# A change to a kernel

A Trainium2 kernel in Tile. Each change is traced through the code before it is run; then its result is given, and at the end why.

## The inputs

From the reference program:

~~~python
D_MODEL = 1024
BATCH = 1
SEQ = 512
DEPTH = 2
GRID_W = 64
CTX_LEN = 256
HEAD_DIM = 128
N_Q_HEADS = 8
N_KV_HEADS = 2
Q_PER_KV = N_Q_HEADS // N_KV_HEADS
ATTN_WIDTH = N_Q_HEADS * HEAD_DIM
KV_WIDTH = N_KV_HEADS * HEAD_DIM
ROPE_THETA = 10000.0
ROPE_AXIS_DIM = HEAD_DIM // 2
ROPE_FREQS = ROPE_AXIS_DIM // 2
Q_BLOCK = 128
SC_WIDTH = D_MODEL
SC_KERNEL = 3
CF_WIDTH = D_MODEL
CF_KERNEL = 31
N_BRANCHES = 3
D_FF = 4 * D_MODEL
NORM_EPS = 1e-6
LN_EPS = 1e-5
OFF_Q = 0
OFF_K = OFF_Q + ATTN_WIDTH
OFF_V = OFF_K + KV_WIDTH
OFF_SC = OFF_V + KV_WIDTH
OFF_CF = OFF_SC + 3 * SC_WIDTH
OFF_GATE = OFF_CF + 2 * CF_WIDTH
D_IN = OFF_GATE + N_BRANCHES * D_MODEL
kernel_name = "hybrid_gated_attn_shortconv_conformer_dit"
_first_inputs = setup_inputs
~~~

The reference program's inputs, by name, type and shape:

~~~text
x: float32 [1, 512, 1024]
c: float32 [1, 1024]
ctx: float32 [1, 256, 1024]
c_ctx: float32 [1024]
w_mod: float32 [2, 1024, 6144]
b_mod: float32 [2, 6144]
g_norm1: float32 [2, 1024]
g_norm2: float32 [2, 1024]
w_in: float32 [2, 1024, 9728]
q_gain: float32 [2, 128]
k_gain: float32 [2, 128]
w_attn_out: float32 [2, 1024, 1024]
w_sc_conv: float32 [2, 3, 1024]
w_sc_out: float32 [2, 1024, 1024]
w_cf_conv: float32 [2, 31, 1024]
b_cf_conv: float32 [2, 1024]
g_cf_ln: float32 [2, 1024]
b_cf_ln: float32 [2, 1024]
w_cf_out: float32 [2, 1024, 1024]
b_cf_out: float32 [2, 1024]
w_o: float32 [2, 1024, 1024]
w_mlp_in: float32 [2, 1024, 4096]
w_mlp_out: float32 [2, 4096, 1024]
g_final: float32 [1024]
~~~

## The kernel

This version passes the check below. Parts that the changes do not touch are left out, as marked.

~~~python
from contextlib import ExitStack
import concourse.bass as bass
import concourse.tile as tile
from concourse import mybir
F32 = mybir.dt.float32
F32R = mybir.dt.float32r
AF = mybir.ActivationFunctionType
ALU = mybir.AluOpType
AX = mybir.AxisListType
PSUM = bass.MemoryType.PSUM
DRAM = bass.MemoryType.DRAM
P = 128
D = 1024
KT = D // P
TL = 512
TC = 256
T = TL + TC
NB_L = TL // P
NB_C = TC // P
NB = NB_L + NB_C
DEPTH = 2
N_FF = 32
FF_CHUNK = 8
K_CF = 31
PAD = K_CF // 2
OFF_K, OFF_V, OFF_SC = 1024, 1280, 1536
OFF_CF, OFF_GATE = 4608, 6656
EPS = 1e-6
LN_EPS = 1e-5
N_A, N_X = 36, 12
N_RAW, N_SPLIT = 4, 4
LEAD = 6
TAPS = 4
Q_GAP = 2
MOD_LATE = 3
P_DVE = ()
CTX_FROM = 4
CTX_STEP = 2
V_LATE = 2
W_O_STEP = 5
N_IN_STEP = 2
def run_all(*gs):
    for g in gs:
        for _ in g:
            pass
class Backbone:
    def __init__(self, ctx, tc, ins, out):
        self.tc, self.nc, self.i, self.out = tc, tc.nc, ins, out
        self.const = ctx.enter_context(tc.tile_pool(name="const", bufs=1))
        self.act = ctx.enter_context(tc.tile_pool(name="act", bufs=1))
        self.small = ctx.enter_context(tc.tile_pool(name="small", bufs=1))
        self.psa = ctx.enter_context(tc.tile_pool(name="psa", bufs=2, space=PSUM))
        self.phase = None
        self.psum_phase(4, 0)
        self.dram = ctx.enter_context(tc.tile_pool(name="dram", bufs=1, space=DRAM))
        self.bg = []
        self.lo_engine = tc.nc.vector
        self.n = 0
    def A(self, cols=T, dt=F32):
        return self.act.tile([P, cols], dt, name="ta", tag="A", bufs=N_A)
    def W(self, tag, bufs, shape, dt=F32):
        return self.act.tile([P] + shape, dt, name=tag, tag=tag, bufs=bufs)
    def X(self, cols=D, dt=F32):
        return self.act.tile([P] + (cols if isinstance(cols, list) else [cols]), dt, name="tx", tag="X", bufs=N_X)
    def st(self, cols=8):
        return self.small.tile([P, cols], F32, name="st", tag="st", bufs=24)
    def PA(self):
        return self.psa.tile([P, 1024], F32, name="pa", tag="pa")
    def PB(self):
        return self.psb.tile([P, 512], F32, name="pb", tag="pb")
    def PV(self):
        return self.psv.tile([P, 1024], F32, name="pv", tag="pv")
    def psum_phase(self, n_b, n_v):
        if self.phase is not None:
            self.phase.close()
        self.phase = ExitStack()
        self.psb = self.phase.enter_context(self.tc.tile_pool(name="psb", bufs=n_b, space=PSUM))
        if n_v:
            self.psv = self.phase.enter_context(self.tc.tile_pool(name="psv", bufs=n_v, space=PSUM))
    def spill(self, shape):
        self.n += 1
        return self.dram.tile(shape, F32, name=f"spill{self.n}")
    def step(self, n=1):
        for _ in range(n):
            for g in list(self.bg):
                if next(g, None) is None:
                    self.bg.remove(g)
    def drain(self, g):
        while g in self.bg:
            if next(g, None) is None:
                self.bg.remove(g)
    def unit(self, src, shape):
        return self.halves(self.load(src, shape), shape)
    def load(self, src, shape):
        nc = self.nc
        raw = self.W("wraw", N_RAW, shape)
        if isinstance(src, list):
            for k, part in enumerate(src):
                nc.sync.dma_start(out=raw[:, k].rearrange("p (s c) -> p s c", s=2), in_=part)
        else:
            nc.sync.dma_start(out=raw, in_=src)
        return raw
    def halves(self, raw, shape):
        nc = self.nc
        hi = self.W("whi", N_SPLIT, shape, F32R)
        nc.scalar.copy(hi, raw)
        lo = self.W("wlo", N_SPLIT, shape, F32R)
        self.lo_engine.tensor_tensor(lo, raw, hi.bitcast(F32), op=ALU.subtract)
        return hi, lo
    def w_cols(self, w, c0):
        return self.unit(w[:, c0:c0 + P].rearrange("(k p) c -> p k c", p=P), [KT, P])
    def w_rows(self, w, r0, c0, cols):
        per = 1024 // cols
        got = []
        for u in range(KT // per):
            r = r0 + u * per * P
            hi, lo = self.unit(w[r:r + per * P, c0:c0 + cols].rearrange("(k p) c -> p k c", p=P), [per, cols])
            got += [(hi[:, k], lo[:, k]) for k in range(per)]
        return got
    def split(self, src, hi, lo, eng=None, act=True):
        nc = self.nc
        if act:
            nc.scalar.copy(hi, src)
        else:
            nc.vector.tensor_copy(hi, src)
        (eng or nc.gpsimd).tensor_tensor(lo, src, hi.bitcast(F32), op=ALU.subtract)
    def mm3(self, ps, ah, al, bh, bl, start, stop):
        nc = self.nc
        nc.tensor.matmul(ps, ah, bh, start=start, stop=False)
        nc.tensor.matmul(ps, al, bh, start=False, stop=False)
        nc.tensor.matmul(ps, ah, bl, start=False, stop=stop)
    def gemm_fm(self, w, c0, act, segs):
        ws = self.w_cols(w, c0)
        ps = self.PA()
        self.fm(ps, ws, act, segs)
        self.step()
        return ps
    def fm(self, ps, ws, act, segs):
        for s, e in segs:
            for k in range(KT):
                self.mm3(ps[:, s:e], ws[0][:, k], ws[1][:, k], act[k][0][:, s:e], act[k][1][:, s:e],
                         k == 0, k == KT - 1)
    def gemm_tm(self, ps, ws, act, b):
        c = slice(b * P, (b + 1) * P)
        for k in range(KT):
            self.mm3(ps, act[k][0][:, c], act[k][1][:, c], ws[k][0], ws[k][1], k == 0, k == KT - 1)
    def setup(self):
        nc, i, c = self.nc, self.i, self.const
        self.ident = c.tile([P, P], F32, name="ident")
        nc.sync.dma_start(out=self.ident, in_=i["ident"])
        self.nhalf = c.tile([P, 8], F32, name="nhalf")
        nc.gpsimd.memset(self.nhalf, -0.5)
        rows = self.X(P)
        nc.sync.dma_start(out=rows[0:KT], in_=i["c"][0].rearrange("(k p) -> k p", p=P))
        nc.sync.dma_start(out=rows[KT:2 * KT], in_=i["c_ctx"].rearrange("(k p) -> k p", p=P))
        ps = self.PB()
        nc.tensor.transpose(ps[:, 0:2 * KT], rows[0:2 * KT], self.ident[0:2 * KT, 0:2 * KT])
        sg = self.st(2 * KT)
        nc.scalar.activation(sg, ps[:, 0:2 * KT], AF.Sigmoid)
        self.cs = c.tile([P, KT, 32], F32, name="cs")
        nc.vector.memset(self.cs, 0.0)
        for r in range(2):
            nc.vector.tensor_tensor(self.cs[:, :, r:r + 1], ps[:, r * KT:(r + 1) * KT][:, :, None],
                                    sg[:, r * KT:(r + 1) * KT][:, :, None], op=ALU.mult)
        self.ones = c.tile([P, 2, 32], F32, name="ones")
        nc.gpsimd.memset(self.ones, 0.0)
        for b in range(2):
            nc.gpsimd.memset(self.ones[:, b, b:b + 1], 1.0)
        self.mc = [c.tile([P, 2, 48], F32, name=f"mc{l}") for l in range(DEPTH)]
        self.cols = {}
        self.scale = [c.tile([P, 2, 2, KT], F32, name=f"scale{l}") for l in range(DEPTH)]
        self.gates = {}
        self.sums = {}
    def setup_cols(self, l):
        nc, i = self.nc, self.i
        names = ["g_norm1", "g_norm2", "b_cf_conv", "g_cf_ln", "b_cf_ln", "b_cf_out"]
        self.cols[l] = self.small.tile([P, 336], F32, name="cols", tag="cols", bufs=1)
        rows = self.X(P)
        nc.scalar.dma_start(out=rows[72:88], in_=i["b_mod"][l, 0:2 * D].rearrange("(k p) -> k p", p=P))
        for n, name in enumerate(names):
            nc.scalar.dma_start(out=rows[n * KT:(n + 1) * KT], in_=i[name][l].rearrange("(k p) -> k p", p=P))
        nc.scalar.dma_start(out=rows[48:72], in_=i["w_sc_conv"][l].rearrange("t (k p) -> (t k) p", p=P))
        yield True
        wc = i["w_cf_conv"][l].rearrange("t (k p) -> (t k) p", p=P)
# ... lines 185 to 188 left out
        for parts in (((rows, 88, 0),), ((ra, 124, 88), (rb, 124, 212))):
            ps = self.PA() if l == 0 else self.PB()
            for r, n, o in parts:
                nc.tensor.transpose(ps[:, o:o + n], r[0:n], self.ident[0:n, 0:n])
            c0, c1 = parts[0][2], o + n
            nc.vector.tensor_copy(self.cols[l][:, c0:c1], ps[:, c0:c1])
            yield True
        self.col = {name: (lambda k, n=n, l=l: self.cols[l][:, n * KT + k:n * KT + k + 1])
                    for n, name in enumerate(names)}
        self.col["sc"] = lambda t, k, l=l: self.cols[l][:, 48 + t * KT + k:49 + t * KT + k]
        self.col["cf"] = lambda t, k, l=l: self.cols[l][:, 88 + t * KT + k:89 + t * KT + k]
    def first_modulation(self, q):
        nc, i = self.nc, self.i
        raws = []
        for k in range(KT):
            raw = self.A(512)
            src = i["w_mod"][0, k * P:(k + 1) * P, 0:2 * D].rearrange("p (s c) -> p s c", s=2)
            nc.sync.dma_start(out=raw.rearrange("p (s c) -> p s c", s=2), in_=src[:, :, q * 256:(q + 1) * 256])
            raws.append(raw)
        yield True
        pa = self.PA()
        for k in range(KT):
            g = k % 4
            nc.tensor.matmul(pa[32 * g:32 * g + 32, 0:512], self.cs[:, k], raws[k], start=k < 4, stop=k >= KT - 4)
        del raws, raw
        rows = self.A(512)
        nc.vector.tensor_copy(rows, pa[:, 0:512])
        yield True
        for j in range(4):
            nc.tensor.transpose(pa[:, 512 + j * P:512 + (j + 1) * P], rows[:, j * P:(j + 1) * P], self.ident)
        parts = pa[:, 512:1024].rearrange("p (s k g c) -> p s k c g", s=2, k=2, g=4)
        o = slice(2 * q, 2 * q + 2)
        for s in range(2):
            to = self.mc[0][:, :, s * KT:(s + 1) * KT][:, :, o].rearrange("p b k -> p k b")
            nc.vector.tensor_reduce(out=to, in_=parts[:, s, :, 0:2], axis=AX.X, op=ALU.add)
            bias = self.cols[0][:, 72 + s * KT:72 + (s + 1) * KT][:, o]
            nc.vector.tensor_tensor(to, to, bias[:, :, None].broadcast_to([P, 2, 2]), op=ALU.add)
        nc.vector.scalar_tensor_tensor(self.scale[0][:, 0, :, o].rearrange("p b k -> p k b"), to, 1.0,
                                       self.cols[0][:, o][:, :, None].broadcast_to([P, 2, 2]),
                                       op0=ALU.add, op1=ALU.mult)
        yield True
    def bias_rows(self, l, r):
        nc = self.nc
        mrow = self.small.tile([P, 512], F32, name="mrow", tag="mrow", bufs=1)
        nc.gpsimd.memset(mrow, 0.0)
        for g in range(4):
            c0 = r * 2048 + g * 512
            nc.sync.dma_start(out=mrow[32 * g:32 * g + 2],
                              in_=self.i["b_mod"][l:l + 1, c0:c0 + 512].broadcast_to([2, 512]))
        return mrow
    def modulation_apart(self, l, r, nb):
        nc, i = self.nc, self.i
        mrow = self.bias_rows(l, r)
        for h in range(2):
            c0 = r * 2048 + h * 1024
            acc = [self.X() for _ in range(nb)]
            for k in range(KT):
                raw = self.W("wraw", N_RAW, [1024])
                nc.sync.dma_start(out=raw, in_=i["w_mod"][l, k * P:(k + 1) * P, c0:c0 + 1024])
                for b in range(nb):
                    c = self.cs[:, k, b:b + 1]
                    if k == 0:
                        nc.scalar.activation(acc[b], raw, AF.Copy, scale=c)
                    else:
                        nc.vector.scalar_tensor_tensor(acc[b], raw, c, acc[b], op0=ALU.mult, op1=ALU.add)
                yield True
            yield True
            yield True
            ps = self.PB()
            for b in range(nb):
                for g in range(2):
                    at = 32 * (2 * h + g)
                    nc.tensor.matmul(ps[at:at + 32], self.ones[:, b], acc[b][:, g * 512:(g + 1) * 512],
                                     start=b == 0, stop=b == nb - 1)
            o = slice(64 * h, 64 * h + 64)
            nc.vector.tensor_tensor(mrow[o], ps[o], mrow[o], op=ALU.add)
            del acc
        yield from self.modulation_out(l, r, mrow)
    def modulation_out(self, l, r, mrow):
        nc = self.nc
        if r > 0:
            self.gates[l, r] = self.spill([2, D])
            for h in range(2):
                row = 32 * (h if r == 1 else 2 + h)
                nc.sync.dma_start(out=self.gates[l, r][:, h * 512:(h + 1) * 512], in_=mrow[row:row + 2])
        for _ in range(MOD_LATE):
            yield True
        pt = self.PB()
        for j in range(4):
            nc.tensor.transpose(pt[:, j * P:(j + 1) * P], mrow[:, j * P:(j + 1) * P], self.ident)
        for b in range(2):
            nc.vector.tensor_copy(
                self.mc[l][:, b, r * 16:(r + 1) * 16].rearrange("p (g j) -> p j g", j=4),
                pt.rearrange("p (j g c) -> p j g c", j=4, c=32)[:, :, :, b])
        yield True
    def norm_scale(self, l, which):
        nc = self.nc
        for b in range(2):
            c0 = 8 if which == 0 else 32
            nc.vector.scalar_tensor_tensor(self.scale[l][:, which, b], self.mc[l][:, b, c0:c0 + 8], 1.0,
                                           self.cols[l][:, which * KT:(which + 1) * KT], op0=ALU.add, op1=ALU.mult)
    def gate_rows(self, l, r, nb):
        got = []
        for b in range(nb):
            t = self.small.tile([P, D], F32, name="gt", tag="gt", bufs=2)
            self.nc.sync.dma_start(out=t, in_=self.gates[l, r][b:b + 1, :].broadcast_to([P, D]))
            got.append(t)
        return got
    def rstd(self, ss, n, mul, add):
        nc = self.nc
        m, r = self.st(), self.st()
        nc.gpsimd.tensor_scalar(out=m[:, 0:n], in0=ss, scalar1=mul, scalar2=add, op0=ALU.mult, op1=ALU.add)
        nc.gpsimd.tensor_tensor(r[:, 0:n], m[:, 0:n], self.nhalf[:, 0:n], op=ALU.pow)
        return r[:, 0:n]
    def half_square(self, b, x, h):
        nc = self.nc
        o = slice(h * 512, (h + 1) * 512)
        ss = self.sums.pop(b, None)
        at = 0 if ss is None else 2
        if at == 0:
            ss = self.sums[b] = self.st()
        nc.scalar.activation(self.A(512), x[:, o], AF.Square, accum_out=ss[:, at:at + 1])
        if at == 0:
            nc.gpsimd.tensor_scalar(out=ss[:, 1:2], in0=ss[:, 0:1], scalar1=1.0, scalar2=D * EPS,
                                    op0=ALU.mult, op1=ALU.add)
            return None
        nc.gpsimd.tensor_scalar(out=ss[:, 3:4], in0=ss[:, 2:3], scalar1=ss[:, 1:2], scalar2=1.0 / D,
                                op0=ALU.add, op1=ALU.mult)
        nc.gpsimd.tensor_tensor(ss[:, 4:5], ss[:, 3:4], self.nhalf[:, 0:1], op=ALU.pow)
        return ss[:, 4:5]
    def modulate(self, l, which, b, xns, c0, hs, wide=False):
        nc = self.nc
        n = len(xns) * P
        for j in range(KT):
            if wide and j % (1024 // n) == 0:
                pa = self.PA()
            at = j % (1024 // n) * n
            ps = pa[:, at:at + n] if wide else self.PB()
            for q, xn in enumerate(xns):
                nc.tensor.transpose(ps[:, q * P:(q + 1) * P], xn[:, j * P:(j + 1) * P], self.ident)
            a = self.scale[l][:, which, b, j:j + 1]
            s0 = 0 if which == 0 else 24
            sh = self.mc[l][:, b, s0 + j:s0 + j + 1]
            hi, lo = hs[j]
            nc.scalar.activation(hi[:, c0:c0 + n], ps[:, 0:n], AF.Identity, bias=sh, scale=a)
            h = self.A(512)
            if j % 2:
                nc.scalar.activation(h[:, 0:n], ps[:, 0:n], AF.Identity, bias=sh, scale=a)
            else:
                nc.vector.tensor_scalar(out=h[:, 0:n], in0=ps[:, 0:n], scalar1=a, scalar2=sh, op0=ALU.mult, op1=ALU.add)
            nc.vector.tensor_tensor(lo[:, c0:c0 + n], h[:, 0:n], hi[:, c0:c0 + n].bitcast(F32), op=ALU.subtract)
            yield True
    def new_pairs(self, n=KT, cols=T):
        return [(self.A(cols, F32R), self.A(cols, F32R)) for _ in range(n)]
    def qk_gemm(self, ws, hs, p):
        nc = self.nc
        ps = self.PB()
        for b in range(2):
            self.gemm_tm(ps[:, b * 256:(b + 1) * 256], ws, hs, 2 * p + b)
        return ps
    def rotary_in(self, l):
        nc, i = self.nc, self.i
        gains, ropes = [], []
        for name in ("k_gain", "q_gain"):
            g = self.small.tile([P, P], F32, name="gain", tag="gain", bufs=2)
            nc.sync.dma_start(out=g, in_=i[name][l:l + 1, :].broadcast_to([P, P]))
            gains.append(g)
        for g in gains:
            rope = self.X(D)
            nc.sync.dma_start(out=rope, in_=i["rope"])
            ropes.append(rope)
        self.tables = gains, ropes
    def rotary(self):
        nc = self.nc
        for g, rope in zip(*self.tables):
            nc.vector.tensor_tensor(rope.rearrange("p (q d) -> p q d", d=P), rope.rearrange("p (q d) -> p q d", d=P),
                                    g[:, None, :].broadcast_to([P, 8, P]), op=ALU.mult)
    def w_qk(self, w, u):
        src = w[u * 256:(u + 1) * 256, 0:2 * D].rearrange("(k p) (s c) -> p k s c", p=P, s=2)
        return self.load([src[:, k, :, 0:256] for k in range(2)], [2, 512])
    def qk_halves(self, raw):
        hi, lo = self.halves(raw, [2, 512])
        return [(hi[:, k], lo[:, k]) for k in range(2)]
    def qk_gemm_all(self, ws, hs, coming):
        nc = self.nc
        ps = [self.PB() for _ in range(NB_L)]
        for k in range(KT):
            next(coming, None)
            for b in range(NB_L):
                c = slice(b * P, (b + 1) * P)
                self.mm3(ps[b], hs[k][0][:, c], hs[k][1][:, c], ws[k][0], ws[k][1], k == 0, k == KT - 1)
        return self.qk_out(ps[0:2]), self.qk_out(ps[2:4])
    def qk_out(self, ps, both=True):
        nc = self.nc
        tk, tq = self.X(512), self.X(512) if both else None
        for b in range(2):
            nc.scalar.copy(tk[:, b * 256:(b + 1) * 256], ps[b][:, 256:512])
            if both:
                nc.vector.tensor_copy(tq[:, b * 256:(b + 1) * 256], ps[b][:, 0:256])
        return tk, tq
    def qk_pair(self, ps, p, gain, rope, apart=False):
        nc = self.nc
        t, t2 = self.X(512) if apart else ps, self.X(512)
# ... lines 392 to 409 left out
    def to_heads(self, t, p, dst):
        nc = self.nc
        ps = self.PB()
        for h in range(2):
            for b in range(2):
                nc.tensor.transpose(ps[:, (2 * h + b) * P:(2 * h + b + 1) * P],
                                    t[:, (2 * b + h) * P:(2 * b + h + 1) * P], self.ident)
        for h in range(2):
            hi, lo = dst[h]
            o = slice(2 * p * P, (2 * p + 2) * P)
            self.split(ps[:, h * 256:(h + 1) * 256], hi[:, o], lo[:, o], eng=nc.vector)
    def attention(self, l, hs, full, coming):
        nc, i = self.nc, self.i
        w = i["w_in"][l]
        heads = []
        def later(keep):
            while len(heads) > keep:
                self.to_heads(*heads.pop(0))
        def key(t, p):
            t, ss = self.qk_pair(t, p, gains[0], ropes[0])
            r = self.rstd(ss[:, 0:4], 4, 1.0 / P, EPS)
            for q in range(4):
                nc.gpsimd.tensor_scalar(out=t[:, q * P:(q + 1) * P], in0=t[:, q * P:(q + 1) * P],
                                        scalar1=r[:, q:q + 1], scalar2=1.0, op0=ALU.mult, op1=ALU.mult)
            heads.append((t, p, kt))
        def query(g, t, p, apart=False):
            qt, qr = qs[g]
            t, ss = self.qk_pair(t, p, gains[1], ropes[1], apart)
            m = self.st()
            nc.gpsimd.tensor_scalar(out=m[:, 0:4], in0=ss[:, 0:4], scalar1=1.0, scalar2=P * EPS,
                                    op0=ALU.mult, op1=ALU.add)
            nc.gpsimd.tensor_tensor(qr[:, 2 * p:2 * p + 2].rearrange("p b h -> p (b h)"), m[:, 0:4],
                                    self.nhalf[:, 0:4], op=ALU.pow)
            heads.append((t, p, qt))
        def new_queries(g):
            qs[g] = self.new_pairs(2), self.small.tile([P, NB, 2], F32, name="qr", tag="qr", bufs=3)
        qs, probs = {}, {}
        ws = []
        coming = coming(ws)
# ... lines 449 to 451 left out
        gains, ropes = self.tables
        for p, (tk, tq) in enumerate(pairs):
            key(tk, p)
            query(0, tq, p)
        pa = self.PA()
        ps = [pa[:, 0:512], pa[:, 512:1024]]
        o = slice(0 if full else 256, 512)
        for k in range(KT):
            next(coming, None)
            for b in range(2):
                c = slice((NB_L + b) * P, (NB_L + b + 1) * P)
                self.mm3(ps[b][:, o], hs[k][0][:, c], hs[k][1][:, c], ws[k][0][:, o], ws[k][1][:, o],
                         k == 0, k == KT - 1)
        tk, tq = self.qk_out(ps, full)
        key(tk, 2)
        if full:
            query(0, tq, 2)
        vt = self.new_pairs(2)
        def v_heads():
            ws = self.w_rows(w, 0, OFF_V, 256)
            for p in range(3):
                ps = self.PB()
                for b in range(2):
                    blk = 2 * p + b
                    self.gemm_tm(ps[:, b * 256:(b + 1) * 256], ws, hs, blk)
                    hi, lo = vt[blk // 3]
                    o = slice((blk % 3) * 256, (blk % 3 + 1) * 256)
                    self.split(ps[:, b * 256:(b + 1) * 256], hi[:, o], lo[:, o], eng=nc.vector)
                later(len(heads) - 2 if p == 0 else 0)
                yield True
        spill = [self.spill([P, T]) for _ in range(8)]
        def queries(g):
            ws = self.w_rows(w, 0, g * 256, 256)
            new_queries(g)
            for p in range(3 if full else 2):
                query(g, self.qk_gemm(ws, hs, p), p, True)
                yield True
                for at in range(1, 4):
                    if at == Q_GAP:
                        later(0)
                    yield True
        def vslice(kb, kv):
            hi, lo = vt[kb // 3]
            o = slice((kb % 3) * 256 + kv * P, (kb % 3) * 256 + (kv + 1) * P)
            return hi[:, o], lo[:, o]
        def scores(n, part):
            h = n % 2
# ... lines 499 to 503 left out
            if part == 2:
                s = self.PB()
                w_ = TC
            for q in range(2):
# ... lines 508 to 534 left out
        def transposed(n, part, kb):
            first = 0 if part < 2 else NB_L
            pt = self.PB()
            for b in range(2):
                for q in range(2):
                    o = slice((kb + b - first) * P, (kb + b - first + 1) * P)
                    nc.tensor.transpose(pt[:, b * 256 + q * P:b * 256 + (q + 1) * P], probs[n, part][q][:, o], self.ident)
            pp = self.X(1024, F32R)
            self.split(pt, pp[:, 0:512], pp[:, 512:1024], eng=nc.vector)
            return pp
# ... lines 545 to 594 left out
        for _ in range(LEAD):
            score_item()
            next(vg, None)
        before = []
        for k, step in enumerate(steps):
# ... lines 600 to 605 left out
        for at in before:
            values(*at)
        return spill
    def cf_conv(self, l, k, u, n, dst, full):
        nc = self.nc
        v = self.X()
        c = self.col
        nc.scalar.activation(v[:, 0:n], u[:, 0:n], AF.Identity, bias=c["b_cf_conv"](k), scale=c["cf"](0, k))
        pv = self.PV()
        for t in range(1, K_CF):
            nc.vector.scalar_tensor_tensor((v if t == K_CF - 1 else pv)[:, 0:n], u[:, t:t + n], c["cf"](t, k),
                                           (v if t == 1 else pv)[:, 0:n], op0=ALU.mult, op1=ALU.add)
            if t % TAPS == 0:
                yield True
        self.bg.append(self.conv_out(k, v, dst, full))
    def conv_out(self, k, v, dst, full):
        nc = self.nc
        yield True
        yield True
        yield True
        nb = NB if full else NB_L
# ... lines 627 to 635 left out
        yield True
    def padded(self, ps, other, pad, full):
        nc = self.nc
        u = self.X()
        nc.gpsimd.memset(u[:, 0:pad], 0.0)
        nc.gpsimd.memset(u[:, pad + TL:2 * pad + TL], 0.0)
        nc.vector.tensor_tensor(u[:, pad:pad + TL], ps[:, 0:TL], other[:, 0:TL], op=ALU.mult)
        if full:
            nc.gpsimd.memset(u[:, 2 * pad + T:3 * pad + T], 0.0)
            nc.vector.tensor_tensor(u[:, 2 * pad + TL:2 * pad + T], ps[:, TL:T], other[:, TL:T], op=ALU.mult)
        return u
    def sigmoid(self, ps, n, dst=None):
        g = self.A() if dst is None else dst
        self.nc.scalar.activation(g[:, 0:n], ps[:, 0:n], AF.Sigmoid)
        return g
    def layer(self, l, hs, x_src, full, last, coming):
# ... lines 652 to 654 left out
        segs = ((0, TL), (TL, T)) if full else ((0, TL),)
        nb = NB if full else NB_L
        o_dram = self.attention(l, hs, full, coming)
        self.lo_engine = nc.gpsimd
# ... lines 659 to 673 left out
                def convs():
                    for kk in range(KT):
                        while len(conv) <= kk:
                            yield True
                        yield from self.cf_conv(l, kk, conv[kk][1], T + PAD if full else TL, v_dram, full)
# ... lines 679 to 710 left out
        self.lo_engine = nc.vector
        self.psum_phase(4, 0)
        zs = []
        def norm_conv():
            for b in range(nb):
                z = self.X()
                nc.sync.dma_start(out=z, in_=v_dram[:, b])
                bs = self.small.tile([P, 2, 6], F32, name="bs", tag="bs", bufs=4)
# ... lines 719 to 731 left out
        for k in range(KT):
# ... lines 733 to 736 left out
            nc.vector.tensor_tensor(g[:, 0:n], ps[:, 0:n], g[:, 0:n], op=ALU.mult)
            nc.gpsimd.tensor_tensor(t[:, 0:n], t[:, 0:n], g[:, 0:n], op=ALU.add)
            nc.sync.dma_start(out=mb[k][:, 0:n], in_=t[:, 0:n])
        self.drain(ln)
        ts = self.new_pairs()
        gs = []
        for k in range(KT):
            g, b_ = self.col["g_cf_ln"](k), self.col["b_cf_ln"](k)
            sg, t = self.A(), self.X(T)
            for s, e in segs:
                pt = self.PB()
                for b in range(s // P, e // P):
                    nc.tensor.transpose(pt[:, b * P - s:(b + 1) * P - s], zs[b][:, k * P:(k + 1) * P], self.ident)
                nc.scalar.activation(sg[:, s:e], pt[:, 0:e - s], AF.Sigmoid, bias=b_, scale=g)
                nc.vector.tensor_scalar(out=t[:, s:e], in0=pt[:, 0:e - s], scalar1=g, scalar2=b_,
                                        op0=ALU.mult, op1=ALU.add)
            nc.vector.tensor_tensor(t[:, 0:n], t[:, 0:n], sg[:, 0:n], op=ALU.mult)
            self.split(t[:, 0:n], ts[k][0][:, 0:n], ts[k][1][:, 0:n])
            gs.append(self.sigmoid(self.gemm_fm(w, OFF_GATE + 2 * D + k * P, hs, segs), n,
                                   self.A() if k < 2 else self.X(T)))
        ms = self.new_pairs()
        for k in range(KT):
            t = self.X(T)
            nc.sync.dma_start(out=t[:, 0:n], in_=mb[k][:, 0:n])
            ps = self.gemm_fm(i["w_cf_out"][l], k * P, ts, segs)
            nc.vector.scalar_tensor_tensor(gs[k][:, 0:n], ps[:, 0:n], self.col["b_cf_out"](k), gs[k][:, 0:n],
                                           op0=ALU.add, op1=ALU.mult)
            nc.gpsimd.tensor_tensor(t[:, 0:n], t[:, 0:n], gs[k][:, 0:n], op=ALU.add)
            self.split(t[:, 0:n], ms[k][0][:, 0:n], ms[k][1][:, 0:n], eng=nc.vector)
        self.drain(mods[1])
        gt = self.gate_rows(l, 1, 2 if full else 1)
        self.norm_scale(l, 1)
        xs = [None] * nb
        h2 = self.new_pairs()
        group = NB_L if full else 2
        xns = []
        part = iter(())
        orders = ((0, range(group)), (1, range(group)), (1, range(group, nb)), (0, range(group, nb)))
        for q, (h, blocks) in enumerate(orders):
            if q != 2:
                ws = self.w_rows(i["w_o"][l], 0, h * 512, 512)
            if q == 3:
                self.lo_engine = nc.gpsimd
            for b in blocks:
                if xs[b] is None:
                    xs[b] = self.X()
                    nc.sync.dma_start(out=xs[b], in_=x_src(b))
                ps = self.PB()
                self.gemm_tm(ps, ws, ms, b)
                for _ in range(W_O_STEP):
# ... lines 787 to 789 left out
                if r is not None:
                    xns.append(self.X())
                    nc.vector.tensor_scalar(out=xns[b], in0=xs[b], scalar1=r, scalar2=None, op0=ALU.mult)
                    if b == group - 1:
                        part = self.modulate(l, 1, 0, xns[:group], 0, h2, wide=True)
        run_all(part)
        part = self.modulate(l, 1, int(full), xns[group:], group * P, h2)
        gt = None
        hid = [None] * N_FF
        nxt = None
        def relu2(f, ps):
            hi, lo = self.new_pairs(1)[0]
            v = self.A()
            nc.vector.tensor_scalar(out=v[:, 0:n], in0=ps[:, 0:n], scalar1=0.0, scalar2=None, op0=ALU.max)
            nc.scalar.activation(hi[:, 0:n], v[:, 0:n], AF.Square)
            nc.vector.tensor_tensor(v[:, 0:n], v[:, 0:n], v[:, 0:n], op=ALU.mult)
            nc.gpsimd.tensor_tensor(lo[:, 0:n], v[:, 0:n], hi[:, 0:n].bitcast(F32), op=ALU.subtract)
            hid[f] = (hi, lo)
        def up(f):
            relu2(f, self.gemm_fm(i["w_mlp_in"][l], f * P, h2, segs))
        n_early = 2 if full else 4
        early = []
        for f in range(n_early):
            if full:
                ps = self.PA()
            else:
                if f % 2 == 0:
                    pa = self.PA()
                ps = pa[:, (f % 2) * 512:(f % 2 + 1) * 512]
            ws = self.w_cols(i["w_mlp_in"][l], f * P)
            self.fm(ps, ws, h2, ((0, group * P),))
            early.append((ps, ws))
            if full or f >= 2:
                for _ in range(KT // 2):
                    next(part, None)
        for f, (ps, ws) in enumerate(early):
            self.fm(ps, ws, h2, ((group * P, n),))
            relu2(f, ps)
        gt = self.gate_rows(l, 2, 2 if full else 1)
        if not last:
            nxt = self.ahead(l + 1)
            self.bg.append(nxt)
        else:
            gf = self.small.tile([P, D], F32, name="gt", tag="gt", bufs=2)
            nc.sync.dma_start(out=gf, in_=i["g_final"][None, :].broadcast_to([P, D]))
            self.g_final = gf
            self.ys = {}
        self.lo_engine = nc.vector
        for f in range(n_early, FF_CHUNK):
            up(f)
        for c in range(N_FF // FF_CHUNK):
# ... lines 841 to 843 left out
            else:
                self.drain(nxt)
            orders = ((0, range(nb)), (1, range(nb)))
            if end == N_FF:
                orders = ((0, range(group)), (1, range(group)), (1, range(group, nb)), (0, range(group, nb)))
            at = None
            for q, (h, blocks) in enumerate(orders):
                if h != at:
                    ws = self.w_rows(i["w_mlp_out"][l], c * FF_CHUNK * P, h * 512, 512)
                    at = h
                for b in blocks:
                    ps = self.PB()
                    self.gemm_tm(ps, ws, hid[c * FF_CHUNK:end], b)
                    self.step()
                    self.residual(xs[b], ps, gt[b >= NB_L], h)
                    for _ in range(N_IN_STEP):
                        next(part, None)
                    if end == N_FF:
                        self.finish(l, b, xs[b], h)
                        if not last and (b, h) == (group - 1, 1):
                            part = self.modulated_in(l + 1)
            for f in range(end + 1, min(end + FF_CHUNK, N_FF)):
                up(f)
    def finish(self, l, b, x, h):
        nc = self.nc
        o = slice(h * 512, (h + 1) * 512)
        if l == DEPTH - 1:
            first = b not in self.sums
# ... lines 872 to 874 left out
            r = self.half_square(b, x, h)
            (nc.gpsimd if first else nc.vector).tensor_tensor(y[:, o], x[:, o], self.g_final[:, o], op=ALU.mult)
            if first:
                return
            u = slice(512 - h * 512, 1024 - h * 512)
            nc.vector.tensor_scalar(out=y[:, o], in0=y[:, o], scalar1=r, scalar2=None, op0=ALU.mult)
            nc.scalar.activation(y[:, u], y[:, u], AF.Copy, scale=r)
            nc.sync.dma_start(out=self.out[0, b * P:(b + 1) * P, u], in_=y[:, u])
            nc.scalar.dma_start(out=self.out[0, b * P:(b + 1) * P, o], in_=y[:, o])
# ... lines 884 to 888 left out
    def modulated_in(self, l):
        if l > 0:
            self.norm_scale(l, 0)
        self.hs = self.new_pairs() if l > 0 else []
        self.lat = self.modulate(l, 0, 0, self.xns[:NB_L], 0, self.hs, wide=True)
        return self.lat
    def norm_in(self, b, x, xn, ps):
        nc = self.nc
        ss = self.st()
        nc.scalar.activation(ps, x, AF.Square, accum_out=ss[:, 0:1])
        r = self.rstd(ss[:, 0:1], 1, 1.0 / D, EPS)
        nc.vector.tensor_scalar(out=xn, in0=x, scalar1=r, scalar2=None, op0=ALU.mult)
        self.xns.append(xn)
    def ahead(self, l):
        cols = self.setup_cols(l)
        next(cols)
        next(cols)
        for _ in range(4):
            yield True
        yield from cols
        yield from self.mods_apart(l, range(3))
    def mods_apart(self, l, rounds):
        for r in rounds:
            yield from self.modulation_apart(l, r, 2 if r == 0 or l < DEPTH - 1 else 1)
    def residual(self, x, ps, gt, h):
        nc = self.nc
        t = self.A(512)
        o = slice(h * 512, (h + 1) * 512)
        nc.vector.tensor_tensor(t, ps, gt[:, o], op=ALU.mult)
        nc.vector.tensor_tensor(x[:, o], x[:, o], t, op=ALU.add)
    def run(self):
# ... lines 920 to 923 left out
        def read(blocks):
            xs = [self.X() for _ in blocks]
            for b, x in zip(blocks, xs):
                nc.sync.dma_start(out=x, in_=x_in(b))
            yield True
            for b, x in zip(blocks, xs):
                self.norm_in(b, x, x, self.X())
            yield True
        lat, self.read_ctx = read(range(NB_L)), read(range(NB_L, NB))
        self.first_cols = self.setup_cols(0)
        next(self.first_cols)
        next(lat)
        self.quarters = [self.first_modulation(q) for q in range(4)]
        self.qk_raws = []
        for q in range(2):
            self.qk_raws.append(self.w_qk(i["w_in"][0], q))
            next(self.quarters[q])
        next(lat)
        next(self.first_cols)
        self.keep = self.spill([TL, D])
        for l in range(DEPTH):
            last = l == DEPTH - 1
            x_src = x_in if l == 0 else (lambda b: self.keep[b * P:(b + 1) * P])
            if l == 0:
                self.modulated_in(l)
            self.layer(l, self.hs, x_src, not last, last, self.first_in if l == 0 else self.next_in)
    def ctx_in(self, l):
        part = self.modulate(l, 0, 1, self.xns[NB_L:], TL, self.hs, wide=True)
        self.xns = []
        return part
    def first_in(self, ws):
        w = self.i["w_in"][0]
        quarters, raws = self.quarters, self.qk_raws
        ws += self.qk_halves(raws[0])
        next(quarters[0])
        next(self.first_cols)
        next(quarters[0])
        for q in range(4):
            if q < 2:
                raws.append(self.w_qk(w, q + 2))
                next(quarters[q + 2])
            if q == 1:
                next(self.read_ctx)
                self.rotary_in(0)
            self.hs += self.new_pairs(2)
            next(self.lat)
            next(self.lat)
            if q < 3:
                ws += self.qk_halves(raws[q + 1])
                next(quarters[q + 1])
            else:
                next(self.read_ctx)
                ctx = self.ctx_in(0)
                next(ctx)
                next(ctx)
            yield True
            if q < 3:
                next(quarters[q + 1])
            else:
                self.rotary()
                run_all(self.first_cols)
            yield True
        for _ in ctx:
            yield True
    def next_in(self, ws):
        l = DEPTH - 1
        raws = [self.w_qk(self.i["w_in"][l], u) for u in range(KT // 2)]
        self.rotary_in(l)
        for raw in raws:
            ws += self.qk_halves(raw)
        self.rotary()
        ctx = self.ctx_in(l)
        for k in range(KT):
            for _ in range(4 if k == 0 else 1):
                next(self.lat, None)
            for _ in range(CTX_STEP if k >= CTX_FROM else 0):
                next(ctx, None)
            yield True
        for _ in ctx:
            yield True
NAMES = ["x", "c", "ctx", "c_ctx", "w_mod", "b_mod", "g_norm1", "g_norm2", "w_in", "q_gain", "k_gain",
         "w_attn_out", "w_sc_conv", "w_sc_out", "w_cf_conv", "b_cf_conv", "g_cf_ln", "b_cf_ln",
         "w_cf_out", "b_cf_out", "w_o", "w_mlp_in", "w_mlp_out", "g_final"]
def shape_constants():
    import numpy as np
    import jax.numpy as jnp
    rows = TL // 64
    row = jnp.repeat(jnp.arange(rows), 64)
    col = jnp.tile(jnp.arange(64), rows)
    pos = jnp.stack([row, col], axis=-1).astype(jnp.float32)
# ... lines 1014 to 1018 left out
    rope = np.concatenate([c.transpose(1, 0, 2).reshape(P, 512), s.transpose(1, 0, 2).reshape(P, 512)], axis=1)
    return {"ident": np.eye(P, dtype=np.float32), "rope": np.ascontiguousarray(rope.astype(np.float32))}
def kernel(**inputs):
    import numpy as np
    import concourse.bacc as bacc
    from concourse.bass_utils import run_bass_kernel_spmd
    nc = bacc.Bacc("TRN2", target_bir_lowering=False, num_devices=1, dynamic_dma_scratch_size=1024)
    arrays, ins = {}, {}
    given = {name: np.ascontiguousarray(inputs[name]) for name in NAMES}
    given.update(shape_constants())
    for name, a in given.items():
        arrays[f"in_{name}"] = a
        ins[name] = nc.dram_tensor(f"in_{name}", a.shape, mybir.dt.from_np(a.dtype), kind="ExternalInput").ap()
    out = nc.dram_tensor("out_0", (1, TL, D), F32, kind="ExternalOutput").ap()
# ... lines 1033 to 1038 left out
~~~

## The check

Each version is built for the chip and then run in the instruction-level simulator with its race detector on. The run must end, and the outputs must be finite and agree with the reference within bounds. A version can fail by a data race, a semaphore race, a deadlock, NaN or inf, wrong values, a read of memory that it has not written, or a refusal by the build. The simulator fills memory that was never written with NaN and refuses most reads of bytes that still belong to an earlier tile. Tile gives a tile its slot at its first write; tiles of one tag take their slots in the order in which the code first writes them, while other ready work may be reordered; a deadlock over slots is found when the kernel is built. The race detector takes semaphore waits and drains, with what follows from them, as order. Queue order serves between TensorE's matmuls and transposes, except in the row-tile case below; on another engine it does not order a compute instruction's write after an earlier compute instruction's read, whatever the distance. It also counts as data races, when nothing orders them, two engines on one PSUM bank and 32-partition quadrant, reads included; two matmuls from different row tiles of one tiling mode into one bank and quadrant; and two Pool instructions in which different Q7 cores both read or both write the same 16 partitions, the cores being counted from each operand's start partition. A wait on an engine's compute instruction covers its earlier compute instructions. Most reads of SBUF or PSUM bytes last written under another tensor's name are refused, padding included.

## Change 1, to the kernel above

~~~diff
--- before.py
+++ after.py
@@ -31,7 +31,7 @@
 N_RAW, N_SPLIT = 4, 4
 LEAD = 6
 TAPS = 4
-Q_GAP = 2
+Q_GAP = 3
 MOD_LATE = 3
 P_DVE = ()
 CTX_FROM = 4
@@ -39,6 +39,7 @@
 V_LATE = 2
 W_O_STEP = 5
 N_IN_STEP = 2
+N_WARM = 56
 def run_all(*gs):
     for g in gs:
         for _ in g:
@@ -128,7 +129,7 @@
         nc = self.nc
         nc.tensor.matmul(ps, ah, bh, start=start, stop=False)
         nc.tensor.matmul(ps, al, bh, start=False, stop=False)
-        nc.tensor.matmul(ps, ah, bl, start=False, stop=stop)
+        self.last_pe = nc.tensor.matmul(ps, ah, bl, start=False, stop=stop)
     def gemm_fm(self, w, c0, act, segs):
         ws = self.w_cols(w, c0)
         ps = self.PA()
@@ -144,6 +145,10 @@
         c = slice(b * P, (b + 1) * P)
         for k in range(KT):
             self.mm3(ps, act[k][0][:, c], act[k][1][:, c], ws[k][0], ws[k][1], k == 0, k == KT - 1)
+    def keep_warm(self, n):
+        ps = self.PB()
+        for _ in range(n):
+            self.nc.tensor.transpose(ps[:, 0:P], self.ident, self.ident)
     def setup(self):
         nc, i, c = self.nc, self.i, self.const
         self.ident = c.tile([P, P], F32, name="ident")
@@ -155,6 +160,7 @@
         nc.sync.dma_start(out=rows[KT:2 * KT], in_=i["c_ctx"].rearrange("(k p) -> k p", p=P))
         ps = self.PB()
         nc.tensor.transpose(ps[:, 0:2 * KT], rows[0:2 * KT], self.ident[0:2 * KT, 0:2 * KT])
+        self.keep_warm(N_WARM)
         sg = self.st(2 * KT)
         nc.scalar.activation(sg, ps[:, 0:2 * KT], AF.Sigmoid)
         self.cs = c.tile([P, KT, 32], F32, name="cs")
@@ -215,7 +221,8 @@
         nc.vector.tensor_copy(rows, pa[:, 0:512])
         yield True
         for j in range(4):
-            nc.tensor.transpose(pa[:, 512 + j * P:512 + (j + 1) * P], rows[:, j * P:(j + 1) * P], self.ident)
+            self.last_pe = nc.tensor.transpose(pa[:, 512 + j * P:512 + (j + 1) * P], rows[:, j * P:(j + 1) * P],
+                                               self.ident)
         parts = pa[:, 512:1024].rearrange("p (s k g c) -> p s k c g", s=2, k=2, g=4)
         o = slice(2 * q, 2 * q + 2)
         for s in range(2):
@@ -239,6 +246,7 @@
     def modulation_apart(self, l, r, nb):
         nc, i = self.nc, self.i
         mrow = self.bias_rows(l, r)
+        held = []
         for h in range(2):
             c0 = r * 2048 + h * 1024
             acc = [self.X() for _ in range(nb)]
@@ -254,15 +262,23 @@
                 yield True
             yield True
             yield True
-            ps = self.PB()
-            for b in range(nb):
-                for g in range(2):
-                    at = 32 * (2 * h + g)
-                    nc.tensor.matmul(ps[at:at + 32], self.ones[:, b], acc[b][:, g * 512:(g + 1) * 512],
-                                     start=b == 0, stop=b == nb - 1)
-            o = slice(64 * h, 64 * h + 64)
-            nc.vector.tensor_tensor(mrow[o], ps[o], mrow[o], op=ALU.add)
+            held += acc
             del acc
+            if len(held) == 2:
+                ps = self.PB()
+                for a, t in enumerate(held):
+                    for g in range(2):
+                        at = 32 * (2 * a + g)
+                        nc.tensor.matmul(ps[at:at + 32], self.ones[:, a if nb == 2 else 0],
+                                         t[:, g * 512:(g + 1) * 512], start=True, stop=True)
+                held = []
+                del t
+                if nb == 2:
+                    o = slice(64 * h, 64 * h + 64)
+                    for b in range(2):
+                        nc.vector.tensor_tensor(mrow[o], ps[64 * b:64 * b + 64], mrow[o], op=ALU.add)
+                else:
+                    nc.vector.tensor_tensor(mrow, ps, mrow, op=ALU.add)
         yield from self.modulation_out(l, r, mrow)
     def modulation_out(self, l, r, mrow):
         nc = self.nc
@@ -330,7 +346,7 @@
             s0 = 0 if which == 0 else 24
             sh = self.mc[l][:, b, s0 + j:s0 + j + 1]
             hi, lo = hs[j]
-            nc.scalar.activation(hi[:, c0:c0 + n], ps[:, 0:n], AF.Identity, bias=sh, scale=a)
+            self.last_act = nc.scalar.activation(hi[:, c0:c0 + n], ps[:, 0:n], AF.Identity, bias=sh, scale=a)
             h = self.A(512)
             if j % 2:
                 nc.scalar.activation(h[:, 0:n], ps[:, 0:n], AF.Identity, bias=sh, scale=a)
@@ -373,8 +389,9 @@
         nc = self.nc
         ps = [self.PB() for _ in range(NB_L)]
         for k in range(KT):
-            next(coming, None)
             for b in range(NB_L):
+                if b % 2 == 0:
+                    next(coming, None)
                 c = slice(b * P, (b + 1) * P)
                 self.mm3(ps[b], hs[k][0][:, c], hs[k][1][:, c], ws[k][0], ws[k][1], k == 0, k == KT - 1)
         return self.qk_out(ps[0:2]), self.qk_out(ps[2:4])
@@ -477,7 +494,6 @@
                     hi, lo = vt[blk // 3]
                     o = slice((blk % 3) * 256, (blk % 3 + 1) * 256)
                     self.split(ps[:, b * 256:(b + 1) * 256], hi[:, o], lo[:, o], eng=nc.vector)
-                later(len(heads) - 2 if p == 0 else 0)
                 yield True
         spill = [self.spill([P, T]) for _ in range(8)]
         def queries(g):
@@ -761,7 +777,7 @@
             ps = self.gemm_fm(i["w_cf_out"][l], k * P, ts, segs)
             nc.vector.scalar_tensor_tensor(gs[k][:, 0:n], ps[:, 0:n], self.col["b_cf_out"](k), gs[k][:, 0:n],
                                            op0=ALU.add, op1=ALU.mult)
-            nc.gpsimd.tensor_tensor(t[:, 0:n], t[:, 0:n], gs[k][:, 0:n], op=ALU.add)
+            (nc.gpsimd if k < KT - 1 else nc.vector).tensor_tensor(t[:, 0:n], t[:, 0:n], gs[k][:, 0:n], op=ALU.add)
             self.split(t[:, 0:n], ms[k][0][:, 0:n], ms[k][1][:, 0:n], eng=nc.vector)
         self.drain(mods[1])
         gt = self.gate_rows(l, 1, 2 if full else 1)
@@ -775,8 +791,6 @@
         for q, (h, blocks) in enumerate(orders):
             if q != 2:
                 ws = self.w_rows(i["w_o"][l], 0, h * 512, 512)
-            if q == 3:
-                self.lo_engine = nc.gpsimd
             for b in blocks:
                 if xs[b] is None:
                     xs[b] = self.X()
@@ -800,31 +814,45 @@
         def relu2(f, ps):
             hi, lo = self.new_pairs(1)[0]
             v = self.A()
-            nc.vector.tensor_scalar(out=v[:, 0:n], in0=ps[:, 0:n], scalar1=0.0, scalar2=None, op0=ALU.max)
+            if isinstance(ps, tuple):
+                for p_, (s, e) in zip(ps, segs):
+                    nc.vector.tensor_scalar(out=v[:, s:e], in0=p_[:, 0:e - s], scalar1=0.0, scalar2=None, op0=ALU.max)
+            else:
+                nc.vector.tensor_scalar(out=v[:, 0:n], in0=ps[:, 0:n], scalar1=0.0, scalar2=None, op0=ALU.max)
             nc.scalar.activation(hi[:, 0:n], v[:, 0:n], AF.Square)
             nc.vector.tensor_tensor(v[:, 0:n], v[:, 0:n], v[:, 0:n], op=ALU.mult)
             nc.gpsimd.tensor_tensor(lo[:, 0:n], v[:, 0:n], hi[:, 0:n].bitcast(F32), op=ALU.subtract)
             hid[f] = (hi, lo)
         def up(f):
             relu2(f, self.gemm_fm(i["w_mlp_in"][l], f * P, h2, segs))
-        n_early = 2 if full else 4
+        n_early = 3 if full else 6
         early = []
         for f in range(n_early):
-            if full:
-                ps = self.PA()
-            else:
+            if full and f < 2:
+                pa = self.PA()
+                ps, whole = (pa[:, 0:TL], pa[:, TL:T]), pa
+            elif full:
+                ps = whole = self.PB(), self.PB()
+            elif f < 4:
                 if f % 2 == 0:
                     pa = self.PA()
-                ps = pa[:, (f % 2) * 512:(f % 2 + 1) * 512]
+                whole = pa[:, (f % 2) * 512:(f % 2 + 1) * 512]
+                ps = whole, whole
+            else:
+                whole = self.PB()
+                ps = whole, whole
             ws = self.w_cols(i["w_mlp_in"][l], f * P)
-            self.fm(ps, ws, h2, ((0, group * P),))
-            early.append((ps, ws))
-            if full or f >= 2:
+            self.fm(ps[0], ws, h2, ((0, group * P),))
+            early.append((ps, whole, ws))
+            if f >= n_early - 2:
                 for _ in range(KT // 2):
                     next(part, None)
-        for f, (ps, ws) in enumerate(early):
-            self.fm(ps, ws, h2, ((group * P, n),))
-            relu2(f, ps)
+        for f, (ps, whole, ws) in enumerate(early):
+            for k in range(KT):
+                o = slice(group * P, n)
+                self.mm3(ps[1][:, 0:n - TL] if full else ps[1][:, o], ws[0][:, k], ws[1][:, k],
+                         h2[k][0][:, o], h2[k][1][:, o], k == 0, k == KT - 1)
+            relu2(f, whole)
         gt = self.gate_rows(l, 2, 2 if full else 1)
         if not last:
             nxt = self.ahead(l + 1)
@@ -854,7 +882,7 @@
                 for b in blocks:
                     ps = self.PB()
                     self.gemm_tm(ps, ws, hid[c * FF_CHUNK:end], b)
-                    self.step()
+                    self.step(2 if c == 0 else 1)
                     self.residual(xs[b], ps, gt[b >= NB_L], h)
                     for _ in range(N_IN_STEP):
                         next(part, None)
@@ -954,6 +982,7 @@
     def first_in(self, ws):
         w = self.i["w_in"][0]
         quarters, raws = self.quarters, self.qk_raws
+        after = lambda ins: self.tc.issue_after(ins.ins)
         ws += self.qk_halves(raws[0])
         next(quarters[0])
         next(self.first_cols)
@@ -966,22 +995,30 @@
                 next(self.read_ctx)
                 self.rotary_in(0)
             self.hs += self.new_pairs(2)
-            next(self.lat)
-            next(self.lat)
-            if q < 3:
-                ws += self.qk_halves(raws[q + 1])
-                next(quarters[q + 1])
-            else:
-                next(self.read_ctx)
+            with after(self.last_pe):
+                next(self.lat)
+                next(self.lat)
+            if q == 3:
+                with after(self.last_act):
+                    next(self.read_ctx)
                 ctx = self.ctx_in(0)
                 next(ctx)
                 next(ctx)
             yield True
+            yield True
             if q < 3:
-                next(quarters[q + 1])
+                with after(self.last_act):
+                    ws += self.qk_halves(raws[q + 1])
+                with after(self.last_pe):
+                    next(quarters[q + 1])
+            else:
+                run_all(self.first_cols)
+            yield True
+            if q < 3:
+                with after(self.last_pe):
+                    next(quarters[q + 1])
             else:
                 self.rotary()
-                run_all(self.first_cols)
             yield True
         for _ in ctx:
             yield True
@@ -998,6 +1035,7 @@
                 next(self.lat, None)
             for _ in range(CTX_STEP if k >= CTX_FROM else 0):
                 next(ctx, None)
+            yield True
             yield True
         for _ in ctx:
             yield True
~~~

### Trace

1. Inventory, in the diff's order.
 - `Q_GAP` goes 2→3; `N_WARM = 56` is new.
 - `mm3` and the first modulation's transposes record `last_pe`.
 - `keep_warm` writes one extra "pb" tile with 56 transposes.
 - `modulation_apart` gathers two accumulators in `held`, writes four 32-partition strips of one bank, and adds them to `mrow`.
 - `modulate` records `last_act`.
 - `qk_gemm_all` steps `coming` twice per k, and the generators gain yields.
 - `v_heads` loses its `later(...)`.
 - The last `w_cf_out` add moves to VectorE. The `lo_engine` switch at q == 3 goes.
 - `relu2` accepts a tuple. `n_early` goes from 2/4 to 3/6, with "pb" tiles for the extra ones.
 - `step` doubles for c == 0.
 - `first_in` is reordered under `issue_after`.

2. `keep_warm`: every transpose reads `ident`, loaded in `setup`, and writes `ps[:, 0:P]` of a fresh "pb" tile that nobody reads. TensorE rewrites its own bytes in queue order. There are four "pb" slots and two in use. No conflict.

3. `modulation_apart`, nb = 2, h = 0: `held` = acc[0], acc[1]. a = 0 writes partitions 0..63 and a = 1 writes 64..127, each strip with `start=True`. The Trainium skill (PSUM page) gives the zero region as bank × written quadrants, so four strips in four quadrants do not clear each other. `mrow[0:64]` receives ps[0:64] and then ps[64:128]. `ones[:, b]` has its one in column b, so rows 32g+0 and 32g+1 get the two batches and the rest get zeros. h = 1 lands in mrow[64:128]. Each add has one PSUM input and one SBUF input, so the two-SBUF-input quadrant matter does not arise. Values agree.

4. nb = 1: after h = 0, `held` has one tile and nothing is issued. After h = 1 it has two; a = h, `ones[:, 0]`, strips 32*(2h+g), and one full add. At most two X tiles are held, as with nb = 2. Correct rows.

5. `later` in `v_heads`: does anything still transpose keys before the scores? The printed remaining calls are in `queries`, at `at == Q_GAP`, and 3 is inside `range(1, 4)`. The caller and the order of generators lie in the left-out lines around `score_item`, `scores` and `values`. This stays open and carries no finding.

6. The `w_cf_out` add on VectorE has both tiles in SBUF starting at partition 0, which is legal. `lo_engine` at q == 3 stays `nc.vector`, as set before, so only the engine of the subtraction changes.

7. Early MLP, layer 0 (`full`, group = 4, n = 768). f = 0, 1: `pa[:, 0:512]` and `pa[:, 512:768]`, two PA tiles of two banks. f = 2: two PB tiles. The second pass writes `ps[1][:, 0:256]`, and `relu2` reads p_[:, 0:512] and p_[:, 0:256]. Shapes match. Weights held: three `whi` and three `wlo` against `N_SPLIT` = 4. `part` is stepped at f ≥ 1, 4+4 = 8 steps, equal to KT. The fourth weight pair comes only in `up(3)`, after the second pass. Closes.

8. Early MLP, layer 1 (`full` false, group = 2, n = 512, n_early = 6). Does the weight ring hold six? `w_cols` → `unit` → `halves` takes `self.W("whi", N_SPLIT, ...)` and `self.W("wlo", N_SPLIT, ...)`, with `N_RAW, N_SPLIT = 4, 4` unchanged.
 - f = 0: whi0 written, read by `self.fm(ps[0], ws, h2, ((0, 256),))`.
 - f = 1, 2, 3: whi1..whi3. All four slots are full.
 - f = 4: whi4 needs a slot, so one of whi0..whi3 must be released first; take whi0, the others being alike.
 whi0 has later readers: the second loop's `mm3(..., ws[0][:, k], ws[1][:, k], h2[k][0][:, o], ...)` for f = 0. Its release therefore waits on those 24 matmuls.

9. Can those matmuls be moved ahead of f = 4's work? Their PSUM target is `pa[:, 0:512]`, which already has its slot, so queue position alone would not prevent it. They read `h2[k]` columns 256:512. These are written by `part = self.modulate(l, 1, int(full), xns[group:], group * P, h2)`, with c0 = 256 and n = 256. That generator is made after `run_all(part)` of the previous one. Its first step is under `if f >= n_early - 2`, which is f = 4, after `self.fm(ps[0], ws, h2, ...)` of f = 4.

10. Could the modulation itself run early, since it does not read whi4? It is not `wide`, so every j takes `self.PB()`. At f = 4 the code takes `whole = self.PB()`, first written by f = 4's `fm`. Tiles of tag "pb" get their first writes in code order. So j = 0's transpose must follow the first matmul of f = 4, even if a PB slot is free.

11. The ring then closes: whi4's write waits for the release of whi0 or, alike, of one of whi1..whi3; that waits for the second pass of f = 0 (or of 1 to 3); that needs h2[:, 256:512] from `modulate`; `modulate` needs PB tiles ordered after f = 4's PB; and that PB's first write is a matmul reading whi4. The four `wlo` slots are full as well. Before the change n_early was 4, exactly four weight pairs. Its early outputs were all in PA, so `modulate`'s PBs had no such predecessor.

12. Remaining places. `step(2 if c == 0 else 1)` only advances background work sooner, and `drain` finishes it. `qk_gemm_all` now makes 16 `next` calls. In `first_in` each q has four yields, so q = 0 covers k = 0, 1 and appends `qk_halves(raws[1])` before k = 2 needs ws[2]. q = 1 appends raws[2] before k = 4, and q = 2 raws[3] before k = 6. `hs` gets two pairs at the start of each q. `last_pe` exists from the quarters' transposes, and `last_act` from the first `next(self.lat)`. In `next_in` two yields per k match the halved pace. No fault here.

13. Weighing: the open point in step 5 rests on unseen lines and would show only when run. The ring in steps 8 to 11 follows from printed lines, holds for any order the scheduler may choose, and is met when slots are assigned at build. The forecast is a deadlock over `whi`/`wlo` and "pb" slots in layer 1.

Verdict before the run: it deadlocks (chance of passing: 7 in 100).

### Result

The version deadlocked.

~~~text
DeadlockException: Deadlock detected!
Tile whi_20170 (needed by I-20171, InstTensorCopy from kernel.py::107) is waiting for a slot of tag 'whi' (without tag= or offset=, a tile's tag is its name) of pool 'act' (bufs=4); all of that tag's slots are held by whi_20048, whi_20078, whi_20109, whi_20139.
Tile wraw_20551 (needed by I-20552, InstDMACopy from kernel.py::102) is waiting for a slot of tag 'wraw' (without tag= or offset=, a tile's tag is its name) of pool 'act' (bufs=4); all of that tag's slots are held by wraw_20168, wraw_20227, wraw_20475, wraw_20513.
If the tiles on a line above must be live at the same time, raise bufs= for their tag or give some of them another tag.
  line 1071, in kernel: with tile.TileContext(nc) as tc, ExitStack() as ctx:
~~~

## Trying a fix

Steps 8 to 11 found this fault. `whi_20170` is the fifth weight half, for f = 4 in layer 1; the four holders, `whi_20048` to `whi_20139`, belong to f = 0 to 3. The `wraw_20551` line follows from the blocked ring. This repair holds two further hi/lo pairs: four "X" tiles of equal size.

~~~diff
--- before.py
+++ after.py
@@ -91,6 +91,6 @@
             if next(g, None) is None:
                 self.bg.remove(g)
-    def unit(self, src, shape):
-        return self.halves(self.load(src, shape), shape)
+    def unit(self, src, shape, spare=False):
+        return self.halves(self.load(src, shape), shape, spare)
     def load(self, src, shape):
         nc = self.nc
@@ -102,13 +102,13 @@
             nc.sync.dma_start(out=raw, in_=src)
         return raw
-    def halves(self, raw, shape):
-        nc = self.nc
-        hi = self.W("whi", N_SPLIT, shape, F32R)
+    def halves(self, raw, shape, spare=False):
+        nc = self.nc
+        hi = self.X(shape, F32R) if spare else self.W("whi", N_SPLIT, shape, F32R)
         nc.scalar.copy(hi, raw)
-        lo = self.W("wlo", N_SPLIT, shape, F32R)
+        lo = self.X(shape, F32R) if spare else self.W("wlo", N_SPLIT, shape, F32R)
         self.lo_engine.tensor_tensor(lo, raw, hi.bitcast(F32), op=ALU.subtract)
         return hi, lo
-    def w_cols(self, w, c0):
-        return self.unit(w[:, c0:c0 + P].rearrange("(k p) c -> p k c", p=P), [KT, P])
+    def w_cols(self, w, c0, spare=False):
+        return self.unit(w[:, c0:c0 + P].rearrange("(k p) c -> p k c", p=P), [KT, P], spare)
     def w_rows(self, w, r0, c0, cols):
         per = 1024 // cols
@@ -842,5 +842,5 @@
                 whole = self.PB()
                 ps = whole, whole
-            ws = self.w_cols(i["w_mlp_in"][l], f * P)
+            ws = self.w_cols(i["w_mlp_in"][l], f * P, f >= N_SPLIT)
             self.fm(ps[0], ws, h2, ((0, group * P),))
             early.append((ps, whole, ws))
~~~

Only f = 4 and 5 of layer 1 take the spare tiles, so `whi` and `wlo` hold four pairs each and all six early chunks stay. "X" then holds four `xs`, at most four `xns` and four weight halves: exactly 12, with no added space. Two "pb" slots remain for `modulate`. An X tile kept alive by a left-out line would deadlock again, and the removed `later` call in `v_heads` may hide a second fault; both leave moderate risk. Chance of passing: 71 in 100.

The patched version passed the check.

The check passed, which confirms that four spare "X" tiles hold the two extra pairs and that the removed `later` call is harmless there; the patched version was not run on a chip. The patch cures the fault for the check and keeps six early chunks. The forecast's "exactly 12" is an upper bound: in the printed code `run_all(part)` finishes the reads of the first two `xns` before the early loop, so their two slots can be free by f = 4. The patch still takes four "X" slots, and enough further live "X" tiles there could close a new ring.

## Why change 1 failed

The deciding rule is slot lifetime: a tile's slot is free for the next tile of its tag only after the last use, here the second loop's reads of `ws[0]` and `ws[1]`. It comes from the code's tags and the message. The link through "pb" rests on the first-write rule and is not reported. Before the change, four pairs fitted `N_SPLIT` = 4 and all early outputs lay in PA tiles.

On a chip. The build stops while the instructions are being ordered, so no program exists and nothing reaches a chip.

The trace in hindsight. Steps 8 to 11 decided it; the reported full `whi` ring confirms step 8.

Step 8's "those 24 matmuls" are not all readers of `whi0`: `mm3` uses `ws[0]`, its `ah`, in two of its three matmuls, so 16 read the `whi` tile and 8 the `wlo` tile. The last of the 24 reads `whi0`, and matmuls complete in order, so the release does come after all of them.

The patched version keeps step 10's `pb` order, with the PB tile for f = 4 ahead of `modulate`'s, and passes: once the weights no longer wait, the order alone closes no cycle.

Step 5 stayed open on left-out lines. The patched version keeps the removed `later(...)` and `Q_GAP = 3`, so that doubt is settled for the check. The strips of steps 3 and 4 and the pacing of step 12 also stand in the patched version.

To carry over. When a change raises the number of loop trips that each keep a tile for a second pass, compare that number with the tag's `bufs`, and check whether the second pass needs work issued only after the trip that overflows the ring. Check also whether a new tile of a shared tag now comes ahead of that work's own tiles.
